# Two transformer blocks: differential attention, gMLP, feed-forward layers, pooling and convolution mixing

A Trainium2 kernel in raw Bass, and a series of changes to it. Each change is traced through the code, then its result is given.

The kernel walks a list of segments, each a matrix product whose weights arrive in pieces through the four-slot buffer raw. The scalar engine rounds each piece into a slot of hi, the vector engine writes the remainder into lo, and the tensor engine multiplies both against A, B or PT, which hold high and low halves as well. Products gather in PSUM groups of four banks that alternate, and the scalar and vector engines evacuate them by the kind of the group. Counting semaphores order everything, among them hi_ready, lo_ready and pieces_used for the rings, psum_free for the banks, act_ready for the operands, and to_act and to_dve between the two evacuating engines. Part of SBUF is shared by overlays that place short-lived buffers over B and over one arena.

## The inputs

The reference program's inputs, by name, type and shape:

~~~text
x: float32 [1, 256, 2048]
p: float32 [1, 1, 256, 256]
w_in: float32 [1, 2048, 5120]
w_out: float32 [1, 2048, 2048]
attn_norm_g: float32 [1, 2048]
ffn_norm_g: float32 [1, 2048]
final_norm_g: float32 [2048]
lambda_q1: float32 [1, 128]
lambda_k1: float32 [1, 128]
lambda_q2: float32 [1, 128]
lambda_k2: float32 [1, 128]
subln_g: float32 [1, 256]
rel_bias: float32 [32, 4]
gmlp_ln_g: float32 [1, 1024]
gmlp_ln_b: float32 [1, 1024]
gmlp_ws: float32 [1, 8, 128, 128]
gmlp_b: float32 [1, 8, 128]
ffn_w1: float32 [1, 2048, 5632]
ffn_w3: float32 [1, 2048, 5632]
ffn_w2: float32 [1, 5632, 2048]
pl_w_up: float32 [1, 256, 2048]
pl_w_gate: float32 [1, 2048, 2048]
meta_tokens_2: float32 [16, 2048]
norm_mix_g_2: float32 [2048]
w_in_2: float32 [2048, 12288]
b_gate_2: float32 [4096]
pool_w_2: float32 [4, 512, 512]
pool_scale_2: float32 [2048]
conv_w_2: float32 [3, 2048]
conv_out_w_2: float32 [2048, 2048]
w_o_2: float32 [2048, 2048]
norm_ffn_g_2: float32 [2048]
w_gate_up_2: float32 [2048, 11264]
w_down_2: float32 [5632, 2048]
norm_final_g_2: float32 [2048]
~~~

## The kernel

This version passes the check below. Parts that the changes do not touch are left out, as marked.

~~~python
import math
from contextlib import ExitStack
import numpy as np
import concourse.bass as bass
from concourse import mybir
ALU = mybir.AluOpType
ACT = mybir.ActivationFunctionType
AXX = mybir.AxisListType.X
F32 = mybir.dt.float32
F32R = mybir.dt.float32r
P = 128
D = 2048
T = 256
META = 16
TM = META + T
KT = D // P
GC = 512
MT = GC // P
HID = 5632
HEADS = 4
CHUNK = 64
EPS = 1e-6
QSCALE = 128 ** -0.5
LAM_INIT = 0.8 - 0.6 * math.exp(-0.3 * 0)
NEG = -1e30
LINE = 512
WINDOWS = (2, 4, 8, 16)
VT0 = META - 2
BROW = 576
TV = TM - VT0
RAWS = 4
RING = 4
AHEAD = 3
V1 = {"attn": 0, "ffn": 16, "fin": 32, "mix2": 48, "ffn2": 64, "subln": 80}
V2 = {"bgate": 0, "pscale": 32, "conv": 48}
V1N, V2N = 82, 96
class Segment:
    def __init__(self, name, turns, kinds, pieces, reads, loads, peel=0):
        self.name, self.turns, self.kinds, self.pieces = name, turns, kinds, pieces
        self.reads = reads
        self.loads = loads
        self.peel = peel
        self.per_turn = pieces * len(kinds)
def schedule():
    s = []
    def add(*a, **k):
        s.append(Segment(*a, **k))
    def pair(w, col, row=0):
        return [(w, row, col, 2 * GC), (w, row, col + GC, 2 * GC)]
    add("v", 1, ["v"] * 2, 8, ("A", "token", 0), pair("w_in", 2048))
    add("qk", 2, ["qk"] * 2, 8, ("A", "halves", 0), pair("w_in", 0), peel=2)
    add("g", 1, ["g"] * 2, 8, ("A", "token", 0), pair("w_in", 4096))
    add("u", 1, ["u"] * 2, 8, ("A", "packed", 0), pair("w_in", 3072))
# ... lines 54 to 68 left out
    n += 4
    ffn(add, "f2", n + 4, ("w_gate_up_2", 0), ("w_gate_up_2", HID), "w_down_2", ["tpart", "tpart", "tlast"], "token")
    g = p = 0
    for x in s:
# ... lines 73 to 76 left out
def ffn(add, name, n, gate, up, down, kinds, layout):
    src = n - 4
    for c, groups in enumerate((4, 4, 3)):
        first = 4 * GC * c
        add(f"{name}_up{c}", groups, ["gate", "up"], 8, ("A", "halves", src),
            [(gate[0], 0, gate[1] + first, GC), (up[0], 0, up[1] + first, GC)], peel=0 if c else 1)
        add(f"{name}_down{c}", 2, [kinds[c]] * 2, 2 * groups, ("B", layout, n),
            [(down, first, 0, 2 * GC), (down, first, GC, 2 * GC)], peel=2 if c == 2 else 0)
        n += groups
    return n + 4 if kinds[2] == "res_gate" else n
PER = {
# ... lines 88 to 92 left out
MORE = {"res_ffn": 2, "res_ffn2": 2, "part": 1, "res_gate": 1, "gate": 1, "up": 1, "plgate": 3, "ga": 1, "gbr": 1,
        "cg": 1, "cb": 1, "cout": 1, "u2": 2, "cv": 0}
SQUARED = {"res_ffn", "res_ffn2", "plgate"}
SIDE = {
# ... lines 97 to 111 left out
    def __init__(self, sem):
        self.sem, self.n, self.turn, self.per = sem, 0, None, 0
    def mark(self, ins):
        ins.then_inc(self.sem, 1)
        self.n += 1
    def skip(self, k=1):
        self.n += k
    def now(self):
        return self.n if self.turn is None else self.turn * self.per + self.n
# ... lines 121 to 138 left out
def bass_two_blocks(nc, ins, out):
    SEGS, TOTAL = schedule()
    with ExitStack() as ctx:
        def sem(name):
            return ctx.enter_context(nc.semaphore(name))
        def sb(name, shape, dt=F32):
            return ctx.enter_context(nc.sbuf_tensor(name, shape, dt))
        def overlay(**shapes):
            with ExitStack() as own:
                return [own.enter_context(nc.sbuf_tensor(n, s[0], s[1])) if isinstance(s, tuple) else
                        own.enter_context(nc.sbuf_tensor(n, s, F32)) for n, s in shapes.items()]
        raw = sb("raw", [P, RAWS, 4, GC])
        hi = sb("hi", [P, RING, 2, GC], F32R)
        lo = sb("lo", [P, RING, 2, GC], F32R)
        A = sb("A", [P, KT, 2 * T], F32R)
        line, _, = overlay(line=[P, HEADS, LINE], pad_line=[P, 1])
        _, ln_rows = overlay(pad_ln=[P, 4 * BROW], ln_rows=[P, 2, 1024])
        _, qk = overlay(pad_qk=[P, 8 * BROW], qk=[P, 16, T])
        _, xtok = overlay(pad_x=[P, 8 * BROW], xtok=[P, 2, D])
        B = sb("B", [P, KT, BROW], F32R)
        h = sb("h", [P, KT, T])
        pb_copy = sb("pb_copy", [P, MT, T])
        work = sb("work", [P, MT, T])
        ident = sb("ident", [P, P])
        ones = sb("ones", [P, P])
        vec1 = sb("vec1", [P, V1N])
        vec2 = sb("vec2", [P, V2N])
        small = sb("small", [P, 64])
        r_row = sb("r_row", [P, TM])
        r_fin = sb("r_fin", [P, T])
        sumsq = sb("sumsq", [P, 2, T])
        tiny = sb("tiny", [P, 2, TM])
        rstd_meta = sb("rstd_meta", [P, META])
        metaT = sb("metaT", [P, KT, META])
        p_in = sb("p_in", [P, 2, T])
        V, U, Gt, bias, wsT, bs_row, probs, probsT = overlay(
            V=[P, 2, 1024], U=[P, 8, T], Gt=[P, 2, 1024], bias=[P, HEADS, T], wsT=[P, 8, P], bs_row=[P, 8, P],
            probs=[P, 2, 3 * P], probsT=[P, 3 * P])
        o_head = work[:, 0:2, :]
        _, relb_in, meta_in, vin1, vin2, relb, onehot, lamv, rb = overlay(
            v_skip=[P, 2048 - 8], relb_in=[32, HEADS], meta_in=[META, D], vin1=[V1N, P], vin2=[V2N, P], relb=[32, HEADS, P],
            onehot=[32, LINE], lamv=[P, 4, P], rb=[P, 2, P])
        _, ws_in = overlay(ws_skip=[P, 2 * 1024 + 2048 + 2048 + 1024 + 1024 + 1024], ws_in=[P, 8, P])
        silu_s, UP, PT = overlay(silu_s=[P, MT, T], UP=[P, KT, T], PT=([P, 2, 2 * T], F32R))
        G1, G2 = overlay(G1=[P, KT, T], G2=[P, KT, T])
        _, win_a, win_b, win_c = overlay(g1_a=[P, KT * T], win_a=[P, MT, TM], win_b=[P, MT, TM], win_c=[P, MT, TM])
        _, cvv, cvg, cvo = overlay(g1_b=[P, KT * T], cvv=[P, MT, TV], cvg=[P, MT, TV], cvo=[P, MT, T])
        _, HT, gfin_row = overlay(silu_b=[P, MT * T], HT=[P, 2, D], gfin_row=[P, D])
        sb("arena", [P, 10368])
        ps = ctx.enter_context(nc.psum_tensor("ps", [P, 8, 512], F32))
        skew = nc.dram_tensor("skewed_lines", [HEADS, P, LINE + 1], F32, kind="Internal").ap()
        raw_landed = [sem(f"raw_landed{i}") for i in range(RAWS)]
        hi_ready, lo_ready, pieces_used = sem("hi_ready"), sem("lo_ready"), sem("pieces_used")
        copied = sem("second_accumulators_copied")
        psum_free = sem("psum_free")
        act_ready = sem("act_ready")
        v_step, s_step = sem("v_step"), sem("s_step")
        to_act, to_dve = sem("to_act"), sem("to_dve")
        v_to_pe, s_to_pe, pe_done = sem("v_to_pe"), sem("s_to_pe"), sem("pe_done")
        consts_set, vecs_landed, early_landed = sem("consts_set"), sem("vecs_landed"), sem("early_landed")
        gmlp_normed = sem("gmlp_normed")
        left_scaled, right_scaled = sem("left_scaled"), sem("right_scaled")
        x_landed = [sem(f"x_landed{i}") for i in range(2)]
        skew_written, bias_landed, late_landed, stored = (
            sem("skew_written"), sem("bias_landed"), sem("late_landed"), sem("stored"))
        NVECS, NEARLY = 9, 9
        block = ctx.enter_context(nc.Block())
        def gain(name, k):
            v, at = (vec1, V1[name]) if name in V1 else (vec2, V2[name])
            return v[:, bass.ds(k + at, 1)]
        def row_of(r, n):
            return r.unsqueeze(1).to_broadcast([P, n, r.shape[1]])
        def some(buf, k, n, a, b):
            return buf[:, bass.ds(k, n), a:b]
        def by_token(x):
            return x.rearrange("p k t -> p t k")
        R = r_row[:, META:TM]
# ... lines 216 to 219 left out
        def _(sp):
# ... lines 221 to 227 left out
            for c in range(2):
                sp.dma_start(xtok[:, :, c * 1024:(c + 1) * 1024],
                             ins["x"][0].rearrange("(a p) d -> p a d", p=P)[:, :, c * 1024:(c + 1) * 1024]).then_inc(x_landed[c], 16)
            def small_loads():
                sp.dma_start(relb_in[:, :], ins["rel_bias"]).then_inc(early_landed, 16)
                sp.dma_start(onehot[:, :], ins["bucket_onehot"]).then_inc(early_landed, 16)
                sp.dma_start(ws_in[:, :, :], ins["gmlp_ws"][0].rearrange("g i j -> i g j")).then_inc(early_landed, 16)
                sp.dma_start(meta_in[:, :], ins["meta_tokens_2"]).then_inc(early_landed, 16)
                for j, name in enumerate(("lambda_q1", "lambda_k1", "lambda_q2", "lambda_k2")):
                    sp.dma_start(lamv[:, j, :], ins[name].to_broadcast([P, P])).then_inc(early_landed, 16)
                sp.dma_start(p_in[:, :, :], ins["p"][0, 0].rearrange("(a p) d -> p a d", p=P)).then_inc(early_landed, 16)
            def weights(name):
                w = ins[name]
                if name == "pool_w_2":
                    return w.rearrange("g (k p) n -> p (g k) n", p=P)
                return (w[0] if len(w.shape) == 3 else w).rearrange("(k p) n -> p k n", p=P)
            for seg in SEGS:
                def run(turn, t):
                    done = 0
                    for name, row, col, step in seg.loads if seg.name != "plup" else seg.loads[::2]:
                        for q in range(max(1, seg.pieces // 2)):
# ... lines 249 to 253 left out
                            if not isinstance(n, int) or n >= RAWS:
                                sp.wait_ge(lo_ready, n * 2 - 2 * RAWS + 2)
                            if seg.name == "plup":
                                src = weights(name)[:, :, col:col + 2 * GC].rearrange("p k (c n) -> p c k n", c=2)
                                for c in range(2):
                                    sp.dma_start(raw[:, slot, 2 * c:2 * c + 2, :], src[:, c]).then_inc(raw_landed[slot], 8 * 2)
                            else:
                                k = row // P + 4 * q
                                sp.dma_start(raw[:, slot, :, :], weights(name)[:, k:k + 4, bass.ds(turn * step + col, GC)]
                                             ).then_inc(raw_landed[slot], 16)
                assert seg.turns == 1 or seg.peel >= seg.turns - 1 or seg.per_turn // 2 % RAWS == 0, seg.name
                turns_of(sp, seg, {}, run)
# ... lines 266 to 270 left out
        PLUP = next(s for s in SEGS if s.name == "plup")
        def landed(n):
            extra = [sum(16 for u in range(2) if (PLUP.p0 // 2 + u) % RAWS == s) for s in range(RAWS)]
            first = PLUP.p0 // 2
            slot = n % RAWS
            return 16 * (n // RAWS + 1) + (extra[slot] if n >= first else 0)
        @block.gpsimd
        def _(pool):
            pool.memset(ident[:, :], 0.0).then_inc(consts_set, 1)
            pool.memset(ones[:, :], 1.0).then_inc(consts_set, 1)
            pool.wait_ge(consts_set, 2)
            pool.affine_select(out=ident[:, :], in_=ident[:, :], compare_op=ALU.not_equal, fill=1.0,
                               base=0, pattern=[[-1, P]], channel_multiplier=1).then_inc(consts_set, 1)
        def first_tile(seg, turn, g):
            if seg.kinds == ["gate", "up"]:
                return turn * MT
            if "cv" in seg.kinds:
                return turn * 2 * MT + g // 3 * MT
            return (turn * len(seg.kinds) + g) * MT
        def walk(eng, tallies, split, evacuate, side, last):
            at = {"split": AHEAD}
            for seg in SEGS:
                def run(turn, t):
                    base = seg.p0 + (t or 0) * seg.per_turn
                    def split_to(end):
                        while at["split"] < end:
                            n = turn * seg.per_turn + seg.p0 + at["split"]
                            if not isinstance(n, int) or n < TOTAL:
                                split(n, base + at["split"])
                            at["split"] += 1
                    for g, kind in enumerate(seg.kinds):
                        G = turn * len(seg.kinds) + seg.g0 + g
# ... lines 303 to 307 left out
                                def more():
                                    left[0] -= 1
                                    split_to(at["split"] + 1)
# ... lines 311 to 325 left out
        def _(act):
            asked, given, ready = Tally(to_act), Tally(to_dve), Tally(act_ready)
            own, pe_out, pe_in = Tally(s_step), Tally(pe_done), Tally(s_to_pe)
            def wait(tally):
                act.wait_ge(tally.sem, tally.now())
            def wait_alone(tally):
                act.wait_ge(tally.sem, tally.now())
                act.nop(nofuse=True)
            def split(n, slot):
                raw_slot = slot // 2 % RAWS
                if isinstance(n, int):
                    act.wait_ge(raw_landed[raw_slot], landed(n // 2))
                elif slot % 2 == 0 or slot < AHEAD:
                    act.wait_ge(raw_landed[raw_slot], turn_landed(n, slot))
                if not isinstance(n, int) or n >= RING:
                    act.wait_ge(pieces_used, n - RING + 1)
                act.activation(hi[:, slot % RING], raw[:, raw_slot, 2 * (slot % 2):2 * (slot % 2) + 2, :],
                               ACT.Copy).then_inc(hi_ready, 1)
            def turn_landed(n, slot):
                s = slot % (2 * RAWS)
                late = 16 * sum((PLUP.p0 // 2 + u) % RAWS == s // 2 for u in range(2)) if slot > PLUP.p0 else 0
                return (n - s) * (16 // (2 * RAWS)) + 16 + late
            before = [None]
            def copy_second(kind, G, end, b0):
                act.wait_ge(pieces_used, end)
                act.wait_ge(psum_free, G)
                if SQUARED & {kind, before[0]}:
                    wait(ready)
                before[0] = kind
                act.activation(pb_copy[:, :, :], ps[:, b0:b0 + 4, T:2 * T], ACT.Copy).then_inc(copied, 1)
            def high_parts(buf, k, a, src, name, n=MT):
                for i in range(n):
                    last = act.activation(buf[:, bass.ds(k + i, 1), a:a + T], src(i), ACT.Copy, scale=gain(name, k + i))
                return last
            def evacuate(kind, G, end, b0, gi, k, more):
# ... lines 361 to 364 left out
                if kind == "g":
                    act.wait_ge(psum_free, G + 1)
                    x = Gt[:, :, gi * GC:(gi + 1) * GC]
                    given.mark(act.activation(x, x, ACT.Gelu_apprx_tanh))
                    return
                if kind == "u":
                    act.wait_ge(psum_free, G + 1)
                    x = U[:, k:k + 4, :]
                    given.mark(act.activation(x, x, ACT.Gelu_apprx_tanh))
                    return
                if kind == "u2":
                    more()
                    more()
                    asked.skip()
                    wait(asked)
                    given.mark(act.activation(some(A, k, 4, 0, T), work[:, :, :], ACT.Copy))
                    ready.skip()
                    return
                if kind == "tlast":
                    act.wait_ge(psum_free, G + 1)
                    for a in range(2):
                        last = act.activation(pb_copy[:, 2 * a:2 * a + 2, :], HT[:, a, gi * GC:(gi + 1) * GC].rearrange(
                            "p (a b) -> p a b", a=2), ACT.Square, accum_out=small[:, 40 + 4 * a + gi:41 + 4 * a + gi])
                    given.mark(last)
                    return
                copy_second(kind, G, end, b0)
                if kind not in ("qk", "plup", "pool"):
                    more()
                if kind in ("qk", "part", "plup", "pool"):
                    return
                if kind in ("res_ffn", "res_ffn2"):
                    asked.skip()
                    wait_alone(asked)
                    given.mark(act.activation(pb_copy[:, :, :], some(h, k, 4, 0, T), ACT.Square))
                    more()
# ... lines 400 to 406 left out
                elif kind == "gate":
                    asked.skip()
                    wait_alone(asked)
                    given.mark(act.activation(silu_s[:, :, :], work[:, :, :], ACT.Silu))
                elif kind in ("up", "cb", "cout"):
                    asked.skip()
                    wait_alone(asked)
                    given.mark(act.activation(some(A if kind == "cb" else B, k, 4, 0, T), work[:, :, :], ACT.Copy))
                    ready.skip()
                elif kind == "plgate":
                    act.wait_ge(psum_free, G + 1)
                    given.mark(act.activation(pb_copy[:, :, :], work[:, :, :], ACT.Sigmoid))
                    more()
                    asked.skip()
                    wait_alone(asked)
                    given.mark(act.activation(work[:, :, :], some(h, k, 4, 0, T), ACT.Square))
                    more()
                    asked.skip()
                    wait_alone(asked)
                    given.mark(act.activation(pb_copy[:, :, :], some(h, k, 4, 0, T), ACT.Square))
                    given.mark(high_parts(B, k, META, lambda i: some(h, k + i, 1, 0, T), "mix2"))
                    ready.skip()
                elif kind in ("ga", "gbr"):
                    asked.skip()
                    wait_alone(asked)
                    for i in range(MT):
                        last = act.activation((G1 if kind == "ga" else G2)[:, bass.ds(k + i, 1), :], work[:, i:i + 1, :],
                                              ACT.Sigmoid, bias=gain("bgate", k + i + (0 if kind == "ga" else KT)))
                    given.mark(last)
                else:
                    raise ValueError(kind)
            def rsqrt_start(var, mid, r):
                asked.skip()
                wait(asked)
                own.mark(act.activation(mid, var, ACT.Ln))
                wait(own)
                given.mark(act.activation(r, mid, ACT.Exp, scale=-0.5))
            def side(step, G, more):
                if step == "token_squares":
                    for c in range(2):
                        act.wait_ge(x_landed[c], 16)
                    for a in range(2):
                        for b in range(2):
                            c = 2 * a + b
                            own.mark(act.activation(pb_copy[:, :, :], xtok[:, a, b * 1024:(b + 1) * 1024].rearrange("p (k t) -> p k t", k=4),
                                                    ACT.Square, accum_out=small[:, 2 + c:3 + c]))
                            wait(own)
                elif step == "token_rstd":
# ... lines 455 to 465 left out
                elif step == "read_bias":
                    act.wait_ge(skew_written, 16)
                    src = bass.AP(tensor=skew.tensor, offset=P - 1, ap=[[LINE, P], [P * (LINE + 1), HEADS], [1, T]])
                    act.dma_start(bias[:, :, :], src).then_inc(bias_landed, 16)
                elif step == "turn_ws":
                    pe_out.skip()
                    asked.skip()
                    wait(asked)
                    given.mark(act.activation(tiny[:, 0, 0:KT * META], metaT[:, :, :].rearrange("p k t -> p (k t)"), ACT.Square))
                    act.wait_ge(pe_done, pe_out.now())
                    act.dma_start(bs_row[:, :, :].rearrange("p g i -> p (g i)"),
                                  ins["gmlp_b"].rearrange("a g i -> a (g i)").to_broadcast([P, 1024])).then_inc(late_landed, 16)
                    act.dma_start(ln_rows[:, 0, :], ins["gmlp_ln_g"].to_broadcast([P, 1024])).then_inc(late_landed, 16)
                    act.dma_start(ln_rows[:, 1, :], ins["gmlp_ln_b"].to_broadcast([P, 1024])).then_inc(late_landed, 16)
                elif step == "meta_rstd":
                    pe_out.skip()
                    rsqrt_start(tiny[:, 0, 0:META], tiny[:, 1, 0:META], rstd_meta[:, :])
                elif step == "lambda":
                    asked.skip()
# ... lines 485 to 571 left out
            def last():
                rsqrt_start(small[:, 36:38], small[:, 38:40], r_tok)
                asked.skip()
                wait(asked)
                for a in range(2):
                    act.activation(HT[:, a, D // 2:D], HT[:, a, D // 2:D], ACT.Copy, scale=r_tok[:, a:a + 1]).then_inc(right_scaled, 1)
            walk(act, {1: asked, 2: given, 3: ready}, split, evacuate, side, last)
        @block.vector
        def _(dve):
            own, asked, given, ready = Tally(v_step), Tally(to_act), Tally(to_dve), Tally(act_ready)
            pe_out, pe_in, second = Tally(pe_done), Tally(v_to_pe), Tally(copied)
            def wait(tally):
                dve.wait_ge(tally.sem, tally.now())
            def step(ins):
                own.mark(ins)
                wait(own)
            def hand(ins):
                asked.mark(ins)
            def split(n, slot):
                dve.wait_ge(hi_ready, n + 1)
                if not isinstance(n, int) or n >= RING:
                    dve.wait_ge(pieces_used, n - RING + 1)
                dve.tensor_tensor(lo[:, slot % RING], raw[:, slot // 2 % RAWS, 2 * (slot % 2):2 * (slot % 2) + 2, :],
                                  hi[:, slot % RING], ALU.subtract).then_inc(lo_ready, 1)
            def add_halves(G, b0, to):
                second.skip()
                wait(second)
                wait(given)
                wait(ready)
                dve.tensor_tensor(to, ps[:, b0:b0 + 4, 0:T], pb_copy[:, :, :], ALU.add).then_inc(psum_free, 1)
                dve.wait_ge(psum_free, G + 1)
            def low_parts(buf, k, a, src, name, n=MT):
                for i in range(n):
                    last = dve.scalar_tensor_tensor(out=buf[:, bass.ds(k + i, 1), a + (T if a == 0 else TM):a + (T if a == 0 else TM) + T],
                                                    in0=src(i), scalar=gain(name, k + i), in1=buf[:, bass.ds(k + i, 1), a:a + T],
                                                    op0=ALU.mult, op1=ALU.subtract)
                return last
            def add_squares(src, row):
                step(dve.tensor_reduce(tiny[:, row, 0:T], by_token(src), AXX, ALU.add))
                step(dve.tensor_tensor(sumsq[:, row, :], sumsq[:, row, :], tiny[:, row, 0:T], ALU.add))
            def evacuate(kind, G, end, b0, gi, k, more):
# ... lines 613 to 675 left out
                elif kind == "plgate":
# ... lines 677 to 695 left out
                    wait(given)
                    ready.mark(low_parts(B, k, META, lambda i: some(h, k + i, 1, 0, T), "mix2"))
                elif kind == "u2":
                    dve.wait_ge(pieces_used, end)
                    dve.tensor_tensor(win_a[:, :, :], ps[:, b0:b0 + 4, 0:TM], row_of(r_row[:, :], MT), ALU.mult).then_inc(psum_free, 1)
                    dve.wait_ge(psum_free, G + 1)
                    more()
                    w, cur, nxt = WINDOWS[gi], win_a, win_b
                    d = 1
                    while d < w:
                        step(dve.tensor_tensor(nxt[:, :, 2 * d - 1:TM], cur[:, :, 2 * d - 1:TM], cur[:, :, d - 1:TM - d], ALU.add))
                        cur, nxt = nxt, win_c if nxt is win_b else win_b
                        d *= 2
                    wait(given)
                    hand(dve.scalar_tensor_tensor(out=work[:, :, :], in0=cur[:, :, META:TM], scalar=1.0 / w,
                                                  in1=win_a[:, :, META:TM], op0=ALU.mult, op1=ALU.subtract))
                    more()
                    finish_split(A, k)
                elif kind == "pool":
                    add_halves(G, b0, work[:, :, :])
                    for i in range(MT):
                        last = dve.scalar_tensor_tensor(out=G1[:, k + i, :], in0=work[:, i, :], scalar=gain("pscale", k + i),
                                                        in1=G1[:, k + i, :], op0=ALU.mult, op1=ALU.mult)
                    step(last)
                elif kind in ("cv", "cg"):
                    dve.wait_ge(pieces_used, end)
                    to = cvv if kind == "cv" else cvg
                    dve.tensor_tensor(to[:, :, :], ps[:, b0:b0 + 4, 0:TV], row_of(r_row[:, VT0:TM], MT), ALU.mult).then_inc(psum_free, 1)
                    if kind == "cg":
                        dve.wait_ge(psum_free, G + 1)
                        step(dve.tensor_tensor(cvg[:, :, :], cvg[:, :, :], cvv[:, :, :], ALU.mult))
                        more()
                        for tap in range(3):
                            for i in range(MT):
                                c = gain("conv", k + i + tap * KT)
                                x = cvg[:, i, tap:tap + T]
                                last = (dve.tensor_scalar(cvo[:, i, :], x, c, None, ALU.mult) if tap == 0 else
                                        dve.scalar_tensor_tensor(out=cvo[:, i, :], in0=x, scalar=c, in1=cvo[:, i, :],
                                                                 op0=ALU.mult, op1=ALU.add))
                            step(last)
                elif kind in ("tpart", "tlast"):
                    dve.wait_ge(pieces_used, end)
                    x = HT[:, :, bass.ds(gi * GC, GC)]
                    dve.tensor_tensor(x, x, ps[:, b0:b0 + 2, :], ALU.add).then_inc(psum_free, 1)
                    if kind == "tlast":
                        given.skip()
                        if not (isinstance(gi, int) and gi == MT - 1):
                            wait(given)
                            times_gain(gi)
                else:
                    raise ValueError(kind)
            def times_gain(gi):
                dve.wait_ge(late_landed, 64)
                x = HT[:, :, bass.ds(gi * GC, GC)]
                dve.tensor_tensor(x, x, row_of(gfin_row[:, bass.ds(gi * GC, GC)], 2), ALU.mult)
            def finish_split(buf, k):
                given.skip()
                wait(given)
                ready.mark(dve.tensor_tensor(some(buf, k, 4, T, 2 * T), work[:, :, :], some(buf, k, 4, 0, T), ALU.subtract))
            def rsqrt(var, mid, r, src, scale, meanwhile=lambda: None):
                hand(dve.tensor_scalar(var, src, scale, EPS, ALU.mult, ALU.add))
                dve.wait_ge(to_act, asked.now())
                meanwhile()
                given.skip()
                wait(given)
                step(dve.tensor_tensor(mid, r, r, ALU.mult))
                step(dve.tensor_tensor(mid, mid, var, ALU.mult))
                step(dve.tensor_scalar(mid, mid, -0.5, 1.5, ALU.mult, ALU.add))
                return dve.tensor_tensor(r, r, mid, ALU.mult)
            def side(what, G, more):
# ... lines 766 to 784 left out
                elif what == "read_bias":
                    dve.wait_ge(bias_landed, 16)
                    step(dve.memset(bias[0:CHUNK, :, P + CHUNK:2 * P], NEG))
                elif what == "turn_ws":
                    pe_out.skip()
# ... lines 790 to 811 left out
                elif what == "layer_norm":
# ... lines 813 to 829 left out
                    more()
                    dve.tensor_tensor(Gt[:, :, :], Gt[:, :, :], row_of(ln_rows[:, 1, :], 2), ALU.add).then_inc(gmlp_normed, 1)
                elif what == "spatial":
                    for c in range(2):
# ... lines 834 to 945 left out
            def x_low(c):
                given.skip()
                wait(given)
                ready.mark(low_parts(A, 4 * c, 0, lambda i: h[:, 4 * c + i:4 * c + i + 1, :], "attn"))
# ... lines 950 to 957 left out
            def last():
                wait(given)
                step(dve.tensor_reduce(small[:, 58:60], small[:, 40:48].rearrange("p (a g) -> p a g", a=2), AXX, ALU.add))
                hand(rsqrt(small[:, 36:38], small[:, 38:40], r_tok, small[:, 58:60], 1.0 / D, lambda: times_gain(MT - 1)))
                dve.wait_ge(to_act, asked.now())
                for a in range(2):
                    dve.tensor_scalar(HT[:, a, 0:D // 2], HT[:, a, 0:D // 2], r_tok[:, a:a + 1], None,
                                      ALU.mult).then_inc(left_scaled, 1)
            walk(dve, {0: own, 1: asked, 2: given, 3: ready, 4: second}, split, evacuate, side, last)
        @block.tensor
        def _(pe):
            done, v_in, s_in = Tally(pe_done), Tally(v_to_pe), Tally(s_to_pe)
            def wait(tally):
                pe.wait_ge(tally.sem, tally.now())
# ... lines 972 to 974 left out
            done.mark(pe.transpose(ps[:, 7, P:P + V2N], vin2[:, :], ident[0:V2N, 0:V2N]))
            for k in range(KT):
                if k % 8 == 0:
                    pe.wait_ge(x_landed[k // 8], 16)
                if k == KT - 2:
                    v_in.skip()
                    wait(v_in)
                for a in range(2):
                    last = pe.transpose(ps[:, k // 2, (k % 2) * T + a * P:(k % 2) * T + (a + 1) * P],
                                        xtok[:, a, k * P:(k + 1) * P], ident[:, :])
                if k % 4 == 3:
                    done.mark(last)
            def high(slot, kk, m):
                return hi[:, slot % RING, kk, m * P:(m + 1) * P]
            def low(slot, kk, m):
                return lo[:, slot % RING, kk, m * P:(m + 1) * P]
            def piece(seg, g, j, slot, b0, gi):
                buf, layout, _ = seg.reads
                X = {"A": A, "B": B, "PT": PT}[buf]
                for kk in range(2):
                    k = 2 * j + kk + (4 * g if seg.name == "pool" else 0)
                    first = j == 0 and kk == 0
                    final = j == seg.pieces - 1 and kk == 1
                    if layout == "token":
                        for a in range(2):
                            Xh, Xl = X[:, k, a * P:(a + 1) * P], X[:, k, T + a * P:T + (a + 1) * P]
                            to = ps[:, b0 + a, :]
                            pe.matmul(to, Xh, hi[:, slot % RING, kk, :], start=first, stop=False)
                            pe.matmul(to, Xh, lo[:, slot % RING, kk, :], start=False, stop=False)
                            last = pe.matmul(to, Xl, hi[:, slot % RING, kk, :], start=False, stop=final)
                        continue
                    for m in range(MT):
                        Wh, Wl = high(slot, kk, m), low(slot, kk, m)
                        if layout in ("halves", "wide_halves") or (layout == "conv" and seg.kinds[g] == "cb"):
                            if layout == "halves":
                                Xh, both, to = X[:, k, 0:T], X[:, k, 0:2 * T], ps[:, b0 + m, :]
                            else:
                                Xh = X[:, k, META:TM]
                                both = X[:, k, 0:2 * TM].rearrange("p (s t) -> p s t", s=2)[:, :, META:TM]
                                to = ps[:, b0 + m, :].rearrange("p (s t) -> p s t", s=2)
                            pe.matmul(to, Wh, both, start=first, stop=False)
                            last = pe.matmul(ps[:, b0 + m, 0:T], Wl, Xh, start=False, stop=final)
                        elif layout == "packed":
                            Xh, Xl = X[:, k, 0:T], X[:, k, T:2 * T]
                            to = ps[:, b0 + m // 2, (m % 2) * T:(m % 2 + 1) * T]
                            pe.matmul(to, Wh, Xh, start=first and m % 2 == 0, stop=False, skip_group_check=True)
                            pe.matmul(to, Wh, Xl, start=False, stop=False, skip_group_check=True)
                            last = pe.matmul(to, Wl, Xh, start=False, stop=final, skip_group_check=True)
                        else:
                            t0 = 0 if layout == "wide" else VT0
                            Xh, Xl = X[:, k, t0:TM], X[:, k, TM + t0:2 * TM]
                            to = ps[:, b0 + m, 0:TM - t0]
                            pe.matmul(to, Wh, Xh, start=first, stop=False)
                            pe.matmul(to, Wh, Xl, start=False, stop=False)
                            last = pe.matmul(to, Wl, Xh, start=False, stop=final)
                last.then_inc(pieces_used, 1)
            def side(seg, what, G):
# ... lines 1032 to 1048 left out
                elif what == "turn_ws":
                    v_in.skip()
                    wait(v_in)
                    for g in range(8):
                        pe.transpose(ps[:, 2 + g // 4, (g % 4) * P:(g % 4 + 1) * P], ws_in[:, g, :], ident[:, :])
                    for k in range(KT):
                        last = pe.transpose(ps[:, 6, k * META:(k + 1) * META], meta_in[:, k * P:(k + 1) * P], ident[0:META, 0:META])
                    done.mark(last)
                elif what == "meta_rstd":
# ... lines 1058 to 1101 left out
                elif isinstance(what, tuple):
                    name, hd = what
                    if name == "scores":
# ... lines 1105 to 1107 left out
                        for m in range(2):
                            q, kk = qk[:, 2 * hd + m, :], qk[:, 8 + 2 * hd + m, :]
                            pe.matmul(ps[:, 2 + m, 0:P], q[:, 0:P], kk[:, 0:P], start=True, stop=True)
                            last = pe.matmul(ps[:, 2 + m, P:3 * P], q[:, P:T], kk[:, 0:T], start=True, stop=True)
                        done.mark(last)
                        v_in.skip()
                    elif name == "turn":
                        wait(v_in)
                        for j in range(3):
                            last = pe.transpose(ps[:, 6, j * P:(j + 1) * P], probs[:, 0, j * P:(j + 1) * P], ident[:, :])
                        done.mark(last)
                    elif name == "pv":
                        s_in.skip()
                        wait(s_in)
                        for e in range(2):
                            c = hd * 256 + e * P
                            pe.matmul(ps[:, 7, e * T:(e + 1) * T], V[:, 0, c:c + P], probsT[:, 0:T], start=True, stop=False)
                            last = pe.matmul(ps[:, 7, e * T + P:(e + 1) * T], V[:, 1, c:c + P], probsT[:, T:3 * P],
                                             start=False, stop=True)
                        done.mark(last)
# ... lines 1128 to 1134 left out
            for seg in SEGS:
                def run(turn, t):
                    for g, kind in enumerate(seg.kinds):
                        G = turn * len(seg.kinds) + seg.g0 + g
                        b0 = 4 * ((seg.g0 + g + (t or 0) * len(seg.kinds)) % 2)
                        if seg.name == "v":
                            pe.wait_ge(to_act, 2 * g + 1)
                        elif not isinstance(G, int) or G >= 2:
                            pe.wait_ge(psum_free, G - 1)
                        if t == 0 and g == 0 and seg.name == "qk":
                            wait(v_in)
                            wait(s_in)
                        for j in range(seg.pieces):
                            n = turn * seg.per_turn + seg.p0 + g * seg.pieces + j
                            slot = seg.p0 + g * seg.pieces + j + (t or 0) * seg.per_turn
                            chunk = g if seg.name == "pool" else j // 2
                            if seg.name == "pool" and j == 0 or seg.name not in ("pool", "plup") and g == 0 and j % 2 == 0:
                                pe.wait_ge(act_ready, seg.reads[2] + chunk + 1)
                            pe.wait_ge(lo_ready, n + 1)
                            piece(seg, g, j, slot, b0, g)
                            if t == 0:
                                for what in SIDE.get((seg.name, g * seg.pieces + j), ()):
                                    side(seg, what, G)
                turns_of(pe, seg, {}, run)
def bucket_onehot():
    rel = np.arange(LINE) - (T - 1)
    n = np.abs(rel)
    large = 8 + (np.log(np.maximum(n, 1).astype(np.float32) / np.float32(8)) / np.float32(math.log(16)) * np.float32(8)).astype(np.int32)
    bucket = np.where(rel > 0, 16, 0) + np.where(n < 8, n, np.minimum(large, 15))
    return (bucket[None, :] == np.arange(32)[:, None]).astype(np.float32)
_INS = ["x", "p", "w_in", "w_out", "attn_norm_g", "ffn_norm_g", "final_norm_g", "lambda_q1", "lambda_k1", "lambda_q2",
        "lambda_k2", "subln_g", "rel_bias", "gmlp_ln_g", "gmlp_ln_b", "gmlp_ws", "gmlp_b", "ffn_w1", "ffn_w3", "ffn_w2",
        "pl_w_up", "pl_w_gate", "meta_tokens_2", "norm_mix_g_2", "w_in_2", "b_gate_2", "pool_w_2", "pool_scale_2",
        "conv_w_2", "conv_out_w_2", "w_o_2", "norm_ffn_g_2", "w_gate_up_2", "w_down_2", "norm_final_g_2"]
def kernel(**inputs):
# ... lines 1170 to 1173 left out
    for name in _INS + ["bucket_onehot"]:
        a = np.ascontiguousarray(inputs[name]) if name in inputs else bucket_onehot()
        arrays[f"in_{name}_dram"] = a
        ins[name] = nc.dram_tensor(f"in_{name}_dram", a.shape, mybir.dt.from_np(a.dtype), kind="ExternalInput").ap()
    out = nc.dram_tensor("out_dram", (1, T, D), F32, kind="ExternalOutput").ap()
# ... lines 1179 to 1182 left out
~~~

## The check

Each version is built for the chip and then run in the instruction-level simulator with its race detector on. The run must end, and the outputs must be finite and agree with the reference within bounds. A version can fail by a data race (a PSUM bank conflict among them), a semaphore race, a deadlock, NaN or inf, wrong values, a read of memory that it has not written, or a refusal by the build. The simulator fills memory that was never written with NaN and refuses most reads of bytes that still belong to an earlier tile.

## Change 1, to the kernel above

~~~diff
--- before.py
+++ after.py
@@ -152,10 +152,10 @@
         lo = sb("lo", [P, RING, 2, GC], F32R)
         A = sb("A", [P, KT, 2 * T], F32R)
         line, _, = overlay(line=[P, HEADS, LINE], pad_line=[P, 1])
-        _, ln_rows = overlay(pad_ln=[P, 4 * BROW], ln_rows=[P, 2, 1024])
-        _, qk = overlay(pad_qk=[P, 8 * BROW], qk=[P, 16, T])
-        _, xtok = overlay(pad_x=[P, 8 * BROW], xtok=[P, 2, D])
-        B = sb("B", [P, KT, BROW], F32R)
+        _, ln_rows = overlay(pad_ln=[P, 4 * 2 * TM], ln_rows=[P, 2, 1024])
+        _, qk = overlay(pad_qk=[P, 8 * 2 * TM], qk=[P, 16, T])
+        _, xtok = overlay(pad_x=[P, 8 * 2 * TM], xtok=[P, 2, D])
+        B = sb("B", [P, KT, 2 * TM], F32R)
         h = sb("h", [P, KT, T])
         pb_copy = sb("pb_copy", [P, MT, T])
         work = sb("work", [P, MT, T])
@@ -171,10 +171,9 @@
         rstd_meta = sb("rstd_meta", [P, META])
         metaT = sb("metaT", [P, KT, META])
         p_in = sb("p_in", [P, 2, T])
-        V, U, Gt, bias, wsT, bs_row, probs, probsT = overlay(
+        V, U, Gt, bias, wsT, bs_row, probs, probsT, o_head = overlay(
             V=[P, 2, 1024], U=[P, 8, T], Gt=[P, 2, 1024], bias=[P, HEADS, T], wsT=[P, 8, P], bs_row=[P, 8, P],
-            probs=[P, 2, 3 * P], probsT=[P, 3 * P])
-        o_head = work[:, 0:2, :]
+            probs=[P, 2, 3 * P], probsT=[P, 3 * P], o_head=[P, 2, T])
         _, relb_in, meta_in, vin1, vin2, relb, onehot, lamv, rb = overlay(
             v_skip=[P, 2048 - 8], relb_in=[32, HEADS], meta_in=[META, D], vin1=[V1N, P], vin2=[V2N, P], relb=[32, HEADS, P],
             onehot=[32, LINE], lamv=[P, 4, P], rb=[P, 2, P])
@@ -1010,7 +1009,7 @@
                                 Xh, both, to = X[:, k, 0:T], X[:, k, 0:2 * T], ps[:, b0 + m, :]
                             else:
                                 Xh = X[:, k, META:TM]
-                                both = X[:, k, 0:2 * TM].rearrange("p (s t) -> p s t", s=2)[:, :, META:TM]
+                                both = X[:, k, :].rearrange("p (s t) -> p s t", s=2)[:, :, META:TM]
                                 to = ps[:, b0 + m, :].rearrange("p (s t) -> p s t", s=2)
                             pe.matmul(to, Wh, both, start=first, stop=False)
                             last = pe.matmul(ps[:, b0 + m, 0:T], Wl, Xh, start=False, stop=final)
~~~

The change narrows each row of B from BROW to 2 * TM elements, with matching pads for its overlays, and moves o_head from a view of work to its own overlay buffer. Two things are to be checked: whether ln_rows, qk and xtok stay within B and clear of B rows written while they are live, and whether o_head's new bytes are available and shared with no live buffer.

The new pads put ln_rows at element 4 * 544 = 2176 and qk and xtok at 8 * 544 = 4352. ln_rows holds 2048 elements and ends at 4224, in row 7. qk and xtok hold 4096 each and end at 8448, below B's 8704. All three start on a row boundary of B, so they lie on the rows they had: 4 to 7, and 8 to 15. Their cover grows inside rows 7 and 15, to columns 415 and 287, and that of line, which starts at B's first element, inside row 3, to column 415. In the printed lines the low half it reaches is written by `low_parts` or `finish_split`, which read the high half of that same row, already covered at least from column 16 to 63, so that its write was already ordered against the covering buffer. `X[:, k, :]` names the same 544 columns.

B gives up 16 * 32 = 512 elements and `o_head=[P, 2, T]` takes 512, so the list that held probsT last ends at the byte where it ended in the kernel above. o_head lies at arena elements 10368 to 10879. The farthest other overlay, ws_in, ends at 9216 + 1024 = 10240, and after `sb("arena", [P, 10368])` no other SBUF tensor is allocated.

Verdict: it passes the check.

Result: the version passed the check.

## Change 2, on top of change 1

~~~diff
--- before.py
+++ after.py
@@ -26,7 +26,6 @@
 LINE = 512
 WINDOWS = (2, 4, 8, 16)
 VT0 = META - 2
-BROW = 576
 TV = TM - VT0
 RAWS = 4
 RING = 4
@@ -183,7 +182,7 @@
         _, win_a, win_b, win_c = overlay(g1_a=[P, KT * T], win_a=[P, MT, TM], win_b=[P, MT, TM], win_c=[P, MT, TM])
         _, cvv, cvg, cvo = overlay(g1_b=[P, KT * T], cvv=[P, MT, TV], cvg=[P, MT, TV], cvo=[P, MT, T])
         _, HT, gfin_row = overlay(silu_b=[P, MT * T], HT=[P, 2, D], gfin_row=[P, D])
-        sb("arena", [P, 10368])
+        sb("arena", [P, 10900])
         ps = ctx.enter_context(nc.psum_tensor("ps", [P, 8, 512], F32))
         skew = nc.dram_tensor("skewed_lines", [HEADS, P, LINE + 1], F32, kind="Internal").ap()
         raw_landed = [sem(f"raw_landed{i}") for i in range(RAWS)]
~~~

The change deletes the constant BROW and enlarges the arena reservation from 10368 to 10900 elements per partition. Two things are to be checked: whether no remaining line of the kernel refers to BROW, and whether the larger arena fits in the partition after all earlier buffers while covering every overlay placed there, o_head included.

BROW sized four things: pad_ln, pad_qk, pad_x and the rows of B. The allocation section is printed whole, from raw to arena, and in the version it starts from these read `4 * 2 * TM`, `8 * 2 * TM` twice and `[P, KT, 2 * TM]`. `piece`, also printed whole, takes its columns by P, T, META, TM and VT0 or as `X[:, k, :]`, and no other printed line names BROW. The constant sizes no buffer any more.

Ahead of the arena stand raw, hi, lo and A with 24576 elements, B with 16 * 544 = 8704, h with 4096, and pb_copy and work with 2048. The tensors from ident to p_in add 2866, which makes 42290. With 10900 more the total is 53190 elements, or 212760 bytes. The Trainium skill's page "SBUF — State Buffer" gives 224 KiB less 16 KiB of scratch, about 212,800 bytes, so some tens of bytes remain; rounding vec1's 328 bytes up to 352 takes 24 of them. The list from V to o_head sums to 10368 + 512 = 10880 elements, inside 10900, and the next longest overlay, ws_in, ends at 10240.

Verdict: it passes the check.

Result: the version passed the check.

## Change 3, to the kernel above

~~~diff
--- before.py
+++ after.py
@@ -1150,8 +1150,7 @@
                             chunk = g if seg.name == "pool" else j // 2
                             if seg.name == "pool" and j == 0 or seg.name not in ("pool", "plup") and g == 0 and j % 2 == 0:
                                 pe.wait_ge(act_ready, seg.reads[2] + chunk + 1)
-                            pe.wait_ge(lo_ready, n + 1)
-                            piece(seg, g, j, slot, b0, g)
+                            piece(seg, g, j, slot, b0, n)
                             if t == 0:
                                 for what in SIDE.get((seg.name, g * seg.pieces + j), ()):
                                     side(seg, what, G)
~~~

The change removes the tensor engine's wait on lo_ready before each piece and passes n instead of g as the last argument of piece. Two things are to be checked: whether the matmuls' reads of hi and lo are ordered after the split writes to the same ring slot, and whether piece computes the same addresses with n as its gi argument.

A slot of hi is written by the scalar engine's `split`, which raises hi_ready. The vector engine's `split` waits `dve.wait_ge(hi_ready, n + 1)`, writes the same slot of lo and raises lo_ready. The deleted `pe.wait_ge(lo_ready, n + 1)` therefore covered both buffers: lo_ready at n + 1 implies hi_ready at n + 1. Before piece 0 of segment v two waits remain, `to_act` at 1 and `act_ready` at 0 + 0 + 1 = 1. The vector engine raises both, through `hand` and through `ready.mark` in `x_low`; the latter reports low parts of A. Neither is the count of hi or of lo.

In `piece` the body uses g, j, slot, b0, kk and m, and never gi, so passing n changes no address.

The first matmul of piece 0 reads `hi[:, slot % RING, kk, :]` once A's first rows are ready. The activation that writes slot 0 may still be waiting for raw_landed or running. Read and write of hi are unordered, a real hazard on the chip as well, and the lo reads that follow have lost the same edge.

Verdict: it fails with a data race.

Result: the version failed with a data race.

~~~text
RaceCondition: Single-core race (core 0)
READ(hi) without proper synchronization with prior op WRITE(hi) which is Activation instruction #6, but this READ is only synchronized with Activation instructions through #5.
Prior Instruction I-2098 : ACT Activation wait:S[raw_landed0]>=16 out=[dt.float32r@hi_set:[[4096, 128], [1, 1024]]] in=[dt.float32@raw_set:[[8192, 128], [1, 1024]], 0, 1, 0] func=ActivationFunctionType.Copy  update:S[hi_ready]++1
Current Instruction I-9633 :  PE Matmult wait:S[act_ready]>=1 out=[dt.float32@ps_set:[[4096, 128], [1, 512]]] in=[dt.float32r@hi_set:[[4096, 128], [1, 512]], dt.float32r@A_set:[[8192, 128], [1, 128]]] start_tensor_calc=True stop_tensor_calc=False tile_size=(128, 128) tile_position=(0, 0) 
~~~
